# A change to a kernel

A Trainium2 kernel in Tile. Each change is traced through the code before it is run; then its result is given, and at the end why.

## The inputs

From the reference program:

~~~python
D_MODEL = 1024
BATCH = 1
SEQ = 512
DEPTH = 2
CHUNK = 64
D_A = D_MODEL // 2
S5_H = 16
S5_G = D_A // S5_H
S5_P = 64
DT_MIN = 1e-3
DT_MAX = 1e-1
D_B = D_MODEL - D_A
POOL_WINDOWS = (2, 4, 8, 16)
POOL_GROUPS = len(POOL_WINDOWS)
POOL_C = D_B // POOL_GROUPS
SB_HEADS = 16
SB_HEAD_DIM = D_MODEL // SB_HEADS
SB_BLOCK = 128
N_EXPERTS = 16
N_EXPERT_GROUPS = 4
EXPERTS_PER_GROUP = N_EXPERTS // N_EXPERT_GROUPS
TOP_K = 2
D_EXPERT = 512
PLE_DIM = 256
DEEPNORM_ALPHA = (2 * DEPTH) ** 0.25
DEEPNORM_BETA = (8 * DEPTH) ** -0.25
LN_EPS = 1e-5
N_EVEN = (DEPTH + 1) // 2
N_ODD = DEPTH // 2
kernel_name = 'hybrid_s5_pool_stickbreak_moe_trunk'
F32 = jnp.float32
~~~

The reference program's inputs, by name, type and shape:

~~~text
x: float32 [1, 512, 1024]
p: float32 [2, 1, 512, 256]
ab_w_in: float32 [1, 1024, 1024]
s5_lambda_re: float32 [1, 32, 64]
s5_lambda_im: float32 [1, 32, 64]
s5_log_dt: float32 [1, 32]
s5_b_re: float32 [1, 32, 64, 16]
s5_b_im: float32 [1, 32, 64, 16]
s5_c_re: float32 [1, 32, 16, 64]
s5_c_im: float32 [1, 32, 16, 64]
s5_d: float32 [1, 32, 16]
s5_w_glu: float32 [1, 512, 512]
pool_w: float32 [1, 4, 128, 128]
pool_scale: float32 [1, 512]
ab_w_out: float32 [1, 1024, 1024]
sb_w_qkv: float32 [1, 1024, 3072]
sb_w_out: float32 [1, 1024, 1024]
ln_mix_g: float32 [2, 1024]
ln_mix_b: float32 [2, 1024]
ln_ffn_g: float32 [2, 1024]
ln_ffn_b: float32 [2, 1024]
router_w: float32 [1024, 16]
router_bias: float32 [16]
moe_w1: float32 [2, 16, 1024, 512]
moe_w3: float32 [2, 16, 1024, 512]
moe_w2: float32 [2, 16, 512, 1024]
ple_w_proj: float32 [2, 256, 1024]
ple_w_gate: float32 [2, 1024, 1024]
~~~

## The kernel

This version passes the check below. Parts that the changes do not touch are left out, as marked.

~~~python
import math
from contextlib import ExitStack
import concourse.bass as bass
import concourse.tile as tile
from concourse import mybir
F32 = mybir.dt.float32
F32R = mybir.dt.float32r
BF = mybir.dt.bfloat16
I32 = mybir.dt.int32
AF = mybir.ActivationFunctionType
OP = mybir.AluOpType
AX = mybir.AxisListType
D = 1024
S = 512
NT = 4
KB = 8
ALPHA = 4.0 ** 0.25
EPS = 1e-5
NE = 16
NR = 17
RING = 6
NH = 5
GATES = (-1, 6, 9, 13)
NEG = -1e30
def dram(ap, offset, dims):
    return bass.AP(tensor=ap.tensor, offset=ap.offset + offset, ap=dims)
class Trunk:
    def __init__(self, ctx, tc, I, out, dbg=None, stop=99):
        self.tc, self.nc, self.I, self.out = tc, tc.nc, I, out
        self.dbgs = dbg or {}
        self.stop = stop
        self.cp = ctx.enter_context(tc.tile_pool(name="cp", bufs=1))
        self.sb = ctx.enter_context(tc.tile_pool(name="sb", bufs=1))
        self.ps = ctx.enter_context(tc.tile_pool(name="ps", bufs=1, space=bass.MemoryType.PSUM))
        self.dp = ctx.enter_context(tc.tile_pool(name="dp", bufs=1, space=bass.MemoryType.DRAM))
        self.queue = []
        self.loaded = 0
        self.used = 0
        self.raws = {}
    def dbg(self, name, ap):
        if name in self.dbgs:
            self.nc.sync.dma_start(self.dbgs[name], ap)
    def slot(self, name, dt=F32):
        return self.sb.tile([128, 2048], dt, tag="raw", bufs=NR, name=name)
    def half4(self, name, dt=F32):
        return self.sb.tile([128, 1024], dt, tag="h", bufs=NH, name=name)
    def bank(self, tag, name):
        return self.ps.tile([128, 512], F32, tag=tag, bufs={"A": 4, "B": 2, "T": 2}[tag], name=name)
    def half(self, name, part):
        return self.slot(f"{name}{part}", F32R).rearrange("p (k t) -> p k t", k=4)
    def xt_pair(self, name):
        return [self.half(name, a) for a in ("h0", "h1", "l0", "l1")]
    def op(self, X, kb, sl=slice(None)):
        return X[kb // 4][:, kb % 4, sl], X[2 + kb // 4][:, kb % 4, sl]
    def ring_pair(self, name):
        h = self.sb.tile([128, 1024], F32R, tag="wh", bufs=RING, name=name + "h")
        l = self.sb.tile([128, 1024], F32R, tag="wl", bufs=RING, name=name + "l")
        return h, l
    def split(self, hi, lo, src):
        self.nc.scalar.activation(hi, src, AF.Copy)
        self.nc.vector.tensor_tensor(lo, src, hi.bitcast(F32), op=OP.subtract)
    def mm3(self, out, s, m, first, last):
        t = self.nc.tensor
        t.matmul(out, s[0], m[0], start=first, stop=False)
        t.matmul(out, s[0], m[1], start=False, stop=False)
        t.matmul(out, s[1], m[0], start=False, stop=last)
    def plan(self, ap, k, n):
        self.queue.append((ap, k, n))
        return len(self.queue) - 1
    def prefetch(self, upto):
        while self.loaded < min(upto, len(self.queue)):
            ap, k, n = self.queue[self.loaded]
            t = self.slot(f"raw{self.loaded}")
            self.nc.sync.dma_start(t[:, :k * n].rearrange("p (k n) -> p k n", k=k),
                                   ap.rearrange("(k p) n -> p k n", p=128))
            self.raws[self.loaded] = t
            self.loaded += 1
    def weights(self, ahead):
        i = self.used
        self.prefetch(i + 1 + ahead)
        self.used += 1
        ap, k, n = self.queue[i]
        raw = self.raws.pop(i)
        kh = min(k, 1024 // n)
        out = []
        for a in range(0, k, kh):
            h, l = self.ring_pair(f"w{i}_{a}")
            self.split(h[:, :kh * n], l[:, :kh * n], raw[:, a * n:(a + kh) * n])
            h, l = (t[:, :kh * n].rearrange("p (k n) -> p k n", k=kh) for t in (h, l))
            out += [(h[:, q, :], l[:, q, :]) for q in range(kh)]
        return out
    def consts(self):
        nc, cp = self.nc, self.cp
        jp = self.slot("jp", I32)[:, :128]
        nc.gpsimd.iota(jp, pattern=[[1, 128]], base=0, channel_multiplier=-1)
        self.ident = cp.tile([128, 128], F32, name="ident")
        nc.vector.tensor_scalar(self.ident, jp, 0.0, None, op0=OP.is_equal)
        self.jp = jp
        self.mhalf = cp.tile([128, 1], F32, name="mhalf")
        nc.vector.memset(self.mhalf, -0.5)
    def late_consts(self):
        nc, cp, jp = self.nc, self.cp, self.jp
        self.tri = cp.tile([128, 128], BF, name="tri")
        nc.vector.tensor_scalar(self.tri, jp, -0.5, None, op0=OP.is_gt)
        self.ones = cp.tile([128, 128], BF, name="ones")
        nc.vector.memset(self.ones, 1.0)
        self.slotrow = cp.tile([128, 128], BF, name="slotrow")
        nc.gpsimd.iota(self.slotrow, pattern=[[1, 128]], base=1, channel_multiplier=0,
                       allow_small_or_imprecise_dtypes=True)
        self.identb = cp.tile([128, 128], BF, name="identb")
        nc.vector.tensor_scalar(self.identb, self.ident, -30000.0, None, op0=OP.mult)
        self.padv = cp.tile([128, 1], F32, name="padv")
        nc.gpsimd.iota(self.padv, pattern=[[1, 1]], base=6000, channel_multiplier=1,
                       allow_small_or_imprecise_dtypes=True)
        self.tokv = cp.tile([128, NT, 2], F32, name="tokv")
        nc.gpsimd.iota(self.tokv, pattern=[[256, NT], [1, 2]], base=1, channel_multiplier=2,
                       allow_small_or_imprecise_dtypes=True)
        self.w16 = cp.tile([128, 16], F32, name="w16")
        nc.gpsimd.iota(self.w16, pattern=[[-1, 16]], base=16, channel_multiplier=0,
                       allow_small_or_imprecise_dtypes=True)
        self.ii = cp.tile([32, 16], F32, name="ii")
        nc.vector.tensor_tensor(self.ii, self.ident[0:32, 0:16], self.ident[0:32, 16:32], op=OP.add)
        self.rbias = cp.tile([128, 16], F32, name="rbias")
        nc.gpsimd.dma_start(self.rbias, dram(self.I["router_bias"], 0, [[0, 128], [1, 16]]))
        self.icnt = cp.tile([128, 16], F32, name="icnt")
        nc.gpsimd.iota(self.icnt, pattern=[[1, 16]], base=1, channel_multiplier=0, allow_small_or_imprecise_dtypes=True)
        nc.vector.reciprocal(self.icnt, self.icnt)
    def transposes(self, xt, i, X):
        nc = self.nc
        for hf in range(2):
            p = self.bank("T", "pT")
            for k in range(4):
                kb = hf * 4 + k
                nc.tensor.transpose(p[:, k * 128:(k + 1) * 128], xt[:, kb * 128:(kb + 1) * 128], self.ident)
            sl = (slice(None), slice(None), slice(i * 128, (i + 1) * 128))
            self.split(X[hf][sl], X[2 + hf][sl], p.rearrange("p (k t) -> p k t", k=4))
    def load_x(self, src, name):
        out = []
        for a in range(2):
            t = self.slot(f"{name}{a}").rearrange("p (i d) -> p i d", i=2)
            for i in range(2):
                r = (2 * a + i) * 128
                self.nc.sync.dma_start(t[:, i, :], src[r:r + 128, :])
                out.append(t[:, i, :])
        return out
    def cmul(self, outr, outi, ar, ai, br, bi, t1, t2, conj=False):
        v = self.nc.vector
        v.tensor_tensor(t1, ar, br, op=OP.mult)
        v.tensor_tensor(t2, ai, bi, op=OP.mult)
        v.tensor_tensor(outr, t1, t2, op=OP.add if conj else OP.subtract)
        v.tensor_tensor(t1, ai, br, op=OP.mult)
        v.tensor_tensor(t2, ar, bi, op=OP.mult)
        v.tensor_tensor(outi, t1, t2, op=OP.subtract if conj else OP.add)
    def s5_load(self):
        nc, I = self.nc, self.I
# ... lines 156 to 162 left out
        ldt = self.cp.tile([16, 2], F32, name="ldt")
# ... lines 164 to 176 left out
        self.dsk = self.cp.tile([128, 4], F32, name="dsk")
        nc.scalar.dma_start(self.dsk, dram(I["s5_d"], 0, [[1, 128], [128, 4]]))
        self.psc = self.cp.tile([128, 4], F32, name="psc")
        nc.scalar.dma_start(self.psc, dram(I["pool_scale"], 0, [[1, 128], [128, 4]]))
    def s5_prep1(self):
# ... lines 182 to 186 left out
        def col():
            n[0] += 1
            return sm[:, n[0] - 1, :]
# ... lines 190 to 192 left out
        pT = self.bank("T", "pT")
# ... lines 194 to 216 left out
        L = sml[:, 1024:1312].rearrange("p (a l g) -> p a l g", a=2, l=9)
# ... lines 218 to 279 left out
        pt = self.slot("s5P").rearrange("p (a g c) -> p a g c", a=2, g=16)
# ... lines 281 to 296 left out
    def s5_prep3(self):
# ... lines 298 to 303 left out
        CT = self.bsl[:, 1024:1536].rearrange("p (a g h) -> p a g h", a=2, g=16)
# ... lines 305 to 307 left out
        M = [self.slot(f"s5M{a}").rearrange("p (g l h) -> p g l h", g=16, l=8) for a in range(2)]
# ... lines 309 to 319 left out
    def s5_prep4(self):
        nc, v = self.nc, self.nc.vector
        self.T = [self.slot(f"s5T{a}").rearrange("p (g x) -> p g x", g=16) for a in range(2)]
# ... lines 323 to 325 left out
        kd = self.dp.tile([16, 4096], F32, name="kd")
# ... lines 327 to 345 left out
    def mixer0(self):
        nc, I = self.nc, self.I
        v = nc.vector
        self.prefetch(1)
        xt = self.load_x(I["x"][0], "x0_")
# ... lines 351 to 358 left out
        U = self.slot("U").rearrange("p (g c) -> p g c", g=32)
        ud = self.dp.tile([512, 512], F32, name="ud")
        def win_block(w, o):
            p = self.bank("A", "pA")
            for kb in range(KB):
                s = tuple(t[:, o * 128:(o + 1) * 128] for t in w[kb])
                self.mm3(p, s, self.op(xp, kb), kb == 0, kb == KB - 1)
            return p
# ... lines 367 to 385 left out
        P = self.P
# ... lines 387 to 442 left out
        Y = self.slot("Ysb").rearrange("p (q j g h) -> p q j g h", q=2, j=8, g=8)
# ... lines 444 to 497 left out
        self.xt = self.load_x(I["x"][0], "x0r_")
        self.out_proj(cat, 0, (1, 0))
    def proj_x(self, ps, i, X, ws, order=range(KB)):
        ts = slice(i * 128, (i + 1) * 128)
        order = list(order)
        for kb in order:
            self.mm3(ps, self.op(X, kb, ts), ws[kb], kb == order[0], kb == order[-1])
    def mixer1(self):
        nc, v = self.nc, self.nc.vector
        gp = nc.gpsimd
        X = self.xt_pair("x2T")
# ... lines 509 to 511 left out
        st = [{}, {}]
        def vproj(hh):
            w = self.weights(1) + self.weights(1)
            vs = self.slot(f"v{hh}").rearrange("p (i d) -> p i d", i=NT)
            for i in range(NT):
                p = self.bank("A", "pA")
                self.proj_x(p, i, X, w)
                nc.scalar.activation(vs[:, i], p, AF.Copy)
            return vs
        def qkv():
            w = self.weights(1)
            Q = self.half("Q", "S")
# ... lines 524 to 533 left out
            H, L = self.half("K", "H"), self.half("K", "L")
# ... lines 535 to 547 left out
        def attend(hh, pg, vs, qk):
            Q, H, L = qk
# ... lines 550 to 596 left out
    def out_proj(self, cat, layer, khs):
        nc, v = self.nc, self.nc.vector
        xt = self.xt
        self.ln_setup("ln_mix", layer)
        self.st = st = self.cp.tile([128, NT, 12], F32, tag="st", bufs=2, name=f"st{layer}m")
        self.load_p(layer)
        self.split_p(layer)
        def finish(nh, i, ps):
            h = slice(nh * 512, (nh + 1) * 512)
            v.scalar_tensor_tensor(xt[i][:, h], xt[i][:, h], ALPHA, ps, op0=OP.mult, op1=OP.add)
            v.bn_stats(st[:, i, nh * 6:(nh + 1) * 6], xt[i][:, h])
        ps = [self.bank("A", "pA") for _ in range(NT)]
        for n, kh in enumerate(khs):
# ... lines 610 to 616 left out
        ws = {}
        for kh in khs:
            for k, w in enumerate(self.weights(4)):
                ws[kh * 4 + k] = w
        for i in range(NT):
            p = self.bank("A", "pA")
            self.proj_x(p, i, cat, ws, [kh * 4 + k for kh in khs for k in range(4)])
            finish(1, i, p)
            self.ln_finish(xt[i], st[:, i], f"{layer}m{i}")
    def load_p(self, layer):
        t = self.slot(f"pn{layer}")
        self.pn = t[:, :1024].rearrange("p (i d) -> p i d", i=NT)
        self.rraw = t[:, 1024:1024 + KB * 16].rearrange("p (k e) -> p k e", k=KB)
        self.nc.scalar.dma_start(self.rraw, self.I["router_w"].rearrange("(k p) e -> p k e", p=128))
        self.nc.scalar.dma_start(self.pn, self.I["p"][layer, 0].rearrange("(i p) d -> p i d", p=128))
    def split_p(self, layer):
        pT = self.slot(f"pT{layer}", F32R).rearrange("p (a k t) -> p a k t", a=2, k=2)
        for k in range(2):
            p = self.bank("T", "pT")
            for i in range(NT):
                self.nc.tensor.transpose(p[:, i * 128:(i + 1) * 128], self.pn[:, i, k * 128:(k + 1) * 128], self.ident)
            self.split(pT[:, 0, k, :], pT[:, 1, k, :], p)
        self.pT = pT
        self.rwa = self.half4("rwa", F32R)[:, :KB * 32].rearrange("p (k a e) -> p k a e", k=KB, a=2)
        self.split(self.rwa[:, :, 0, :], self.rwa[:, :, 1, :], self.rraw)
    def ln_setup(self, nm, layer):
        t = self.slot(f"{nm}{layer}").rearrange("p (a d) -> p a d", a=2)
        for a, s in enumerate("gb"):
            self.nc.gpsimd.dma_start(t[:, a, :], dram(self.I[f"{nm}_{s}"], layer * D, [[0, 128], [1, D]]))
        self.lng, self.lnb = t[:, 0, :], t[:, 1, :]
    def ln_finish(self, x, st, name):
        nc, v = self.nc, self.nc.vector
        mv = self.cp.tile([128, 4], F32, tag="mv", bufs=4, name="mv" + name)
        v.bn_aggr(mv[:, 0:2], st)
        v.tensor_scalar(mv[:, 2:3], mv[:, 1:2], EPS, None, op0=OP.add)
        nc.gpsimd.tensor_tensor(mv[:, 3:4], mv[:, 2:3], self.mhalf, op=OP.pow)
        v.scalar_tensor_tensor(x, x, mv[:, 0:1], self.lng, op0=OP.subtract, op1=OP.mult)
        v.scalar_tensor_tensor(x, x, mv[:, 3:4], self.lnb, op0=OP.mult, op1=OP.add)
    def route(self, X, layer):
        nc, v, cp = self.nc, self.nc.vector, self.cp
        rt = self.half4("rt")
        pr = self.bank("B", "pB")
        for kb in range(KB):
            nc.tensor.matmul(pr[:32], self.rwa[:, kb].rearrange("p a e -> p (a e)"), self.op(X, kb)[0],
                             start=(kb == 0), stop=False)
            nc.tensor.matmul(pr[:16], self.rwa[:, kb, 0], self.op(X, kb)[1],
                             start=False, stop=(kb == KB - 1))
        rs = rt[:32, 0:512]
        v.tensor_copy(rs, pr[:32])
        pl = self.bank("T", "pT")
        for i in range(NT):
            nc.tensor.matmul(pl[:, i * 16:(i + 1) * 16], rs[:, i * 128:(i + 1) * 128], self.ii, start=True, stop=True)
        off = [512]
        def f(*shape):
            n = 1
            for x in shape:
                n *= x
            o = off[0]
            off[0] += n
            names = "abc"[:len(shape)]
            ap = rt[:, o:o + n]
            if len(shape) > 1:
                pat = " ".join(names)
                ap = ap.rearrange(f"p ({pat}) -> p {pat}", **{c: x for c, x in zip(names, shape)})
            return ap
        sc, sel = f(NT, 16), f(NT, 16)
        nc.scalar.activation(sc, pl[:, :64].rearrange("p (a b) -> p a b", a=NT), AF.Sigmoid)
        v.tensor_tensor(sel, sc, self.rbias[:, None, :].to_broadcast([128, NT, 16]), op=OP.add)
        s4 = sel.rearrange("p a (g e) -> p (a g) e", g=4)
        mx, mn = f(16, 2), f(16, 2)
        v.tensor_tensor(mx, s4[:, :, 0:4:2], s4[:, :, 1:4:2], op=OP.max)
        v.tensor_tensor(mn, s4[:, :, 0:4:2], s4[:, :, 1:4:2], op=OP.min)
        t1, t2, t3 = f(NT, 4), f(NT, 4), f(NT, 4)
        fl = lambda ap: ap.rearrange("p a b -> p (a b)")
        v.tensor_tensor(fl(t1), mx[:, :, 0], mx[:, :, 1], op=OP.max)
        v.tensor_tensor(fl(t2), mx[:, :, 0], mx[:, :, 1], op=OP.min)
# ... lines 693 to 698 left out
        v.tensor_reduce(red, t1, AX.X, OP.max)
        v.tensor_tensor(t1, t1, red.to_broadcast(bc4), op=OP.is_equal)
        v.tensor_tensor(t1, t1, self.w16[:, None, 0:4].to_broadcast(bc4), op=OP.mult)
        v.tensor_reduce(red, t1, AX.X, OP.max)
        v.tensor_tensor(t1, t1, red.to_broadcast(bc4), op=OP.is_equal)
        v.tensor_scalar(t2, t1, -1.0, -NEG, op0=OP.add, op1=OP.mult)
        sm = f(NT, 16)
        ge = lambda ap: ap.rearrange("p a (g e) -> p (a g) e", g=4)
        b44 = [128, 16, 4]
        v.tensor_tensor(ge(sm), ge(sel), fl(t1)[:, :, None].to_broadcast(b44), op=OP.mult)
        v.tensor_tensor(ge(sm), ge(sm), fl(t2)[:, :, None].to_broadcast(b44), op=OP.add)
        m = f(2, NT, 16)
        e16 = f(NT, 16)
        for k in range(2):
            v.tensor_reduce(red, sm, AX.X, OP.max)
            v.tensor_tensor(e16, sm, red.to_broadcast(bc16), op=OP.is_equal)
            v.tensor_tensor(e16, e16, self.w16[:, None, :].to_broadcast(bc16), op=OP.mult)
            v.tensor_reduce(red, e16, AX.X, OP.max)
            v.tensor_tensor(m[:, k], e16, red.to_broadcast(bc16), op=OP.is_equal)
            if k == 0:
                v.scalar_tensor_tensor(sm, m[:, 0], 2 * NEG, sm, op0=OP.mult, op1=OP.add)
        mb = cp.tile([128, NT, 16], BF, tag="mb", bufs=1, name=f"mb{layer}")
        v.tensor_tensor(mb, m[:, 0], m[:, 1], op=OP.add)
        pp = self.bank("T", "pT")
        for i in range(NT):
            o = pp[:, i * 16:(i + 1) * 16]
            for q in range(i):
                nc.tensor.matmul(o, self.ones, mb[:, q, :], start=(q == 0), stop=False)
            nc.tensor.matmul(o, self.tri, mb[:, i, :], start=(i == 0), stop=True)
        for q in range(NT):
            nc.tensor.matmul(pp[:, 64:80], self.ones, mb[:, q, :], start=(q == 0), stop=(q == NT - 1))
        v.tensor_reduce(red[:, 0], pp[:, 64:80], AX.X, OP.max)
        self.flag = cp.tile([128, 1], I32, tag="flag", bufs=2, name=f"flag{layer}")
        v.tensor_scalar(self.flag, red[:, 0], 128.5, None, op0=OP.is_gt)
        keep = cp.tile([128, 2, NT, 17], F32, tag="keep", bufs=1, name=f"keep{layer}")
        pos = keep[:, :, :, 16:17]
        self.gates = gt = cp.tile([128, 3, NT, 1], F32, tag="gates", bufs=2, name=f"gates{layer}")
        for k in range(2):
            v.tensor_tensor(e16, m[:, k], pp[:, :64].rearrange("p (a b) -> p a b", a=NT), op=OP.mult)
            v.tensor_reduce(pos[:, k], e16, AX.X, OP.add)
        self.pos = pos
        self.val = val = keep[:, :, :, :16]
        for k in range(2):
            v.tensor_tensor(val[:, k], m[:, k], self.tokv[:, :, k:k + 1].to_broadcast(bc16), op=OP.mult)
        self.ix, self.iy = self.lists(0, f"{layer}")
        for k in range(2):
            v.tensor_tensor(e16, m[:, k], sc, op=OP.mult)
            v.tensor_reduce(gt[:, k], e16, AX.X, OP.add)
        v.tensor_tensor(gt[:, 2], gt[:, 0], gt[:, 1], op=OP.add)
        v.reciprocal(gt[:, 2], gt[:, 2])
        for k in range(2):
            v.tensor_tensor(gt[:, k], gt[:, k], gt[:, 2], op=OP.mult)
    def lists(self, base, name, oh=None, pl=None):
        nc, v, cp = self.nc, self.nc.vector, self.cp
        pos = self.pos
        if base:
            pos = cp.tile([128, 2, NT, 1], F32, tag="pos", bufs=1, name="pos" + name)
            v.tensor_scalar(pos, self.pos, -float(base), None, op0=OP.add)
        oh = (self.half4("oh") if oh is None else oh).rearrange("p (x s) -> p x s", x=8)
        pl = self.bank("T", "pT") if pl is None else pl
        for k in range(2):
            for i in range(NT):
                x = k * NT + i
                v.tensor_scalar(oh[:, x], self.slotrow, pos[:, k, i], None, op0=OP.is_equal)
                nc.tensor.matmul(pl[:, :16], oh[:, x], self.val[:, k, i], start=(x == 0), stop=(x == 2 * NT - 1))
        ix = cp.tile([128, 16], I32, tag="ix", bufs=2, name="ix" + name)
        iy = cp.tile([128, 16], I32, tag="iy", bufs=2, name="iy" + name)
        pf = cp.tile([128, 16], F32, tag="pf", bufs=1, name="pf" + name)
        v.tensor_scalar(pf, pl[:, :16], 0.5, self.padv, op0=OP.is_lt, op1=OP.mult)
        v.scalar_tensor_tensor(iy, pl[:, :16], -1.0, pf, op0=OP.add, op1=OP.add)
        v.tensor_scalar(ix, iy, 1, None, op0=OP.logical_shift_right)
        return ix, iy
    def ffn(self, layer, last):
        nc, v = self.nc, self.nc.vector
        xt = self.xt
        X = self.xt_pair(f"x{layer}T")
        xd = self.dp.tile([S, D], F32, name=f"xd{layer}")
        yd = self.dp.tile([2 * S, D], F32, name=f"yd{layer}")
        pT = self.pT
        xgs = self.slot(f"xg{layer}").rearrange("p (a d) -> p a d", a=2)
        nc.gpsimd.memset(xgs, 0.0)
        for i in range(NT):
            nc.gpsimd.dma_start(xd[i * 128:(i + 1) * 128, :], xt[i])
            self.transposes(xt[i], i, X)
        self.prefetch(self.used + 2 * GATES.count(-1) + 7)
        self.route(X, layer)
        def gather(e):
            nc.gpsimd.indirect_dma_start(
                out=xgs[:, e % 2, :], out_offset=None, in_=xd[:, :],
                in_offset=bass.IndirectOffsetOnAxis(ap=self.ix[:, e:e + 1], axis=0),
                bounds_check=S - 1, oob_is_err=False)
        gather(0)
        gather(1)
        def ple(p, i, w):
            ts = slice(i * 128, (i + 1) * 128)
            for k in range(2):
                self.mm3(p, (pT[:, 0, k, ts], pT[:, 1, k, ts]), w[k], k == 0, k == 1)
        LA = 6
        def gate(c):
            w = self.weights(LA)
            wp = self.weights(LA)
            cs = slice(c * 256, (c + 1) * 256)
            for b in range(2):
                p = self.bank("A" if c < ng else "B", "pG").rearrange("p (i n) -> p i n", i=2)
                for i in range(2):
                    self.proj_x(p[:, i], 2 * b + i, X, w)
                sg = self.half4("sg")[:, :512].rearrange("p (i n) -> p i n", i=2)
                nc.scalar.activation(sg, p, AF.Sigmoid)
                p = self.bank("B", "pB").rearrange("p (i n) -> p i n", i=2)
                for i in range(2):
                    ple(p[:, i], 2 * b + i, wp)
                v.tensor_tensor(sg, sg, p, op=OP.mult)
                for i in range(2):
                    x = xt[2 * b + i][:, cs]
                    v.scalar_tensor_tensor(x, x, ALPHA, sg[:, i], op0=OP.mult, op1=OP.add)
        ng = GATES.count(-1)
        for c in range(ng):
            gate(c)
        def load_g(e):
            g = self.slot(f"g{layer}_{e}", F32R).rearrange("p (a k t) -> p a k t", a=2, k=KB)
            for hf in range(2):
                p = self.bank("T", "pT")
                for k in range(4):
                    kb = hf * 4 + k
                    nc.tensor.transpose(p[:, k * 128:(k + 1) * 128], xgs[:, e % 2, kb * 128:(kb + 1) * 128], self.ident)
                ks = slice(hf * 4, hf * 4 + 4)
                self.split(g[:, 0, ks], g[:, 1, ks], p.rearrange("p (k t) -> p k t", k=4))
            if e + 2 < NE:
                gather(e + 2)
            return g
        def up(g, hh, kh):
            for a in range(2):
                w = self.weights(LA)
                for k in range(4):
                    kb = kh * 4 + k
                    self.mm3(hh[a], (g[:, 0, kb], g[:, 1, kb]), w[k], kb == 0, kb == KB - 1)
        def act(hh):
            sg = self.half4("sg")[:, :512]
            nc.scalar.activation(sg, hh[0], AF.Silu)
            v.tensor_tensor(sg, sg, hh[1], op=OP.mult)
            return sg
        def down(e, sg):
            sT = self.half4("sT", F32R).rearrange("p (a k t) -> p a k t", a=2, k=4)
            p = self.bank("T", "pT")
            for k in range(4):
                nc.tensor.transpose(p[:, k * 128:(k + 1) * 128], sg[:, k * 128:(k + 1) * 128], self.ident)
            self.split(sT[:, 0], sT[:, 1], p.rearrange("p (k t) -> p k t", k=4))
            ysb = self.half4("ysb")
            for nh in range(2):
                w = self.weights(LA)
                py = self.bank("B", "pB")
                for k in range(4):
                    self.mm3(py, (sT[:, 0, k], sT[:, 1, k]), w[k], k == 0, k == 3)
                nc.scalar.activation(ysb[:, nh * 512:(nh + 1) * 512], py, AF.Copy)
            nc.gpsimd.indirect_dma_start(
                out=yd[:, :], out_offset=bass.IndirectOffsetOnAxis(ap=self.iy[:, e:e + 1], axis=0),
                in_=ysb, in_offset=None, bounds_check=2 * S - 1, oob_is_err=False)
        g = load_g(0)
        hh = [self.bank("A", "pA"), self.bank("A", "pA")]
        up(g, hh, 0)
        gn = load_g(1)
        up(g, hh, 1)
        for e in range(NE):
            LA = 6 if e <= GATES[-1] else 10
            sg = act(hh)
            if e + 1 < NE:
                hn = [self.bank("A", "pA"), self.bank("A", "pA")]
                up(gn, hn, 0)
                hh = hn
            down(e, sg)
            if e in GATES:
                gate(GATES.index(e))
            if e + 1 < NE:
                g = gn
                if e + 2 < NE:
                    gn = load_g(e + 2)
                up(g, hh, 1)
        self.overflow(layer, xd, yd)
        self.ln_setup("ln_ffn", layer)
        st = self.cp.tile([128, NT, 12], F32, tag="st", bufs=2, name=f"st{layer}f")
        for i in range(NT):
            yt = self.slot(f"yt{layer}")
            nc.gpsimd.dma_start(yt, yd[i * 256:(i + 1) * 256, :].rearrange("(p a) d -> p (a d)", a=2))
            for k in range(2):
                v.scalar_tensor_tensor(xt[i], yt[:, k * D:(k + 1) * D], self.gates[:, k, i], xt[i],
                                       op0=OP.mult, op1=OP.add)
            for nh in range(2):
                v.bn_stats(st[:, i, nh * 6:(nh + 1) * 6], xt[i][:, nh * 512:(nh + 1) * 512])
            self.ln_finish(xt[i], st[:, i], f"{layer}f{i}")
            if last:
                nc.gpsimd.dma_start(self.out[i * 128:(i + 1) * 128, :], xt[i])
    def overflow(self, layer, xd, yd):
        nc, v, I = self.nc, self.nc.vector, self.I
        rv = nc.values_load(self.flag[0:1, 0:1], min_val=0, max_val=1,
                            skip_runtime_bounds_check_because="a comparison gives 0 or 1")
        with self.tc.If(rv > 0):
            xs = self.slot("xs").rearrange("p (k t) -> p k t", k=16)
            xo = self.slot("xo")
            xo, yo = xo[:, :D], xo[:, D:]
            wb = [self.slot(f"wo{a}") for a in range(2)]
            so = self.half4("so")[:, :512]
            id2 = self.sb.tile([128, 2], I32, tag="id2", bufs=1, name="id2")
            hh = [self.bank("A", "pA"), self.bank("A", "pA")]
            pt = self.bank("T", "pT")
            py = self.bank("B", "pB")
            nc.gpsimd.memset(xo, 0.0)
            for kk in range(1, NT):
                ix, iy = self.lists(kk * 128, f"o{layer}_{kk}", wb[0][:, :1024], pt)
                ld = self.dp.tile([128, 32], I32, name=f"ld{layer}_{kk}")
                nc.gpsimd.dma_start(ld[:, :16], ix)
                nc.gpsimd.dma_start(ld[:, 16:], iy)
                with self.tc.For_i(0, NE) as e:
                    for a in range(2):
                        nc.gpsimd.dma_start(id2[:, a:a + 1], ld[:, bass.ds(e + 16 * a, 1)])
                    nc.gpsimd.indirect_dma_start(
                        out=xo, out_offset=None, in_=xd[:, :],
                        in_offset=bass.IndirectOffsetOnAxis(ap=id2[:, 0:1], axis=0),
                        bounds_check=S - 1, oob_is_err=False)
                    for hf in range(2):
                        for k in range(4):
                            kb = hf * 4 + k
                            nc.tensor.transpose(pt[:, k * 128:(k + 1) * 128], xo[:, kb * 128:(kb + 1) * 128], self.ident)
                        v.tensor_copy(xs[:, hf * 4:hf * 4 + 4, :], pt.rearrange("p (k t) -> p k t", k=4))
                    for a, nm in enumerate(("moe_w1", "moe_w3")):
                        for kh in range(2):
                            w = wb[kh].rearrange("p (k n) -> p k n", k=4)
                            nc.sync.dma_start(w, I[nm][layer, bass.ds(e, 1), kh * 512:(kh + 1) * 512, :].rearrange(
                                "o (k p) n -> p (o k) n", p=128))
                            for k in range(4):
                                kb = kh * 4 + k
                                nc.tensor.matmul(hh[a], xs[:, kb, :], w[:, k, :], start=(kb == 0), stop=(kb == KB - 1))
                    nc.scalar.activation(so, hh[0], AF.Sigmoid)
                    v.tensor_tensor(so, so, hh[0], op=OP.mult)
                    v.tensor_tensor(so, so, hh[1], op=OP.mult)
                    for k in range(4):
                        nc.tensor.transpose(pt[:, k * 128:(k + 1) * 128], so[:, k * 128:(k + 1) * 128], self.ident)
                    v.tensor_copy(xs[:, 8:12, :], pt.rearrange("p (k t) -> p k t", k=4))
                    for nh in range(2):
                        w = wb[nh].rearrange("p (k n) -> p k n", k=4)
                        nc.sync.dma_start(w, I["moe_w2"][layer, bass.ds(e, 1), :, nh * 512:(nh + 1) * 512].rearrange(
                            "o (k p) n -> p (o k) n", p=128))
                        for k in range(4):
                            nc.tensor.matmul(py, xs[:, 8 + k, :], w[:, k, :], start=(k == 0), stop=(k == 3))
                        v.tensor_copy(yo[:, nh * 512:(nh + 1) * 512], py)
                    nc.gpsimd.indirect_dma_start(
                        out=yd[:, :], out_offset=bass.IndirectOffsetOnAxis(ap=id2[:, 1:2], axis=0),
                        in_=yo, in_offset=None, bounds_check=2 * S - 1, oob_is_err=False)
    def plan_mixer0(self):
        I = self.I
        win = I["ab_w_in"][0]
        for c in range(4):
            self.plan(win[:, c * 256:(c + 1) * 256], 8, 256)
        self.plan(I["s5_w_glu"][0], 4, 512)
        self.plan(I["pool_w"][0].rearrange("g c d -> (g c) d"), 4, 128)
        self.plan_out(I["ab_w_out"][0], (1, 0))
    def plan_out(self, wo, khs):
        for nh in range(2):
            for kh in khs:
                self.plan(wo[kh * 512:(kh + 1) * 512, nh * 512:(nh + 1) * 512], 4, 512)
    def plan_mixer1(self):
        wq = self.I["sb_w_qkv"][0]
        def v(hh):
            for kh in range(2):
                self.plan(wq[kh * 512:(kh + 1) * 512, 2048 + hh * 512:2048 + (hh + 1) * 512], 4, 512)
        def qk(hh, pg):
            for a in range(2):
                c = a * 1024 + hh * 512 + pg * 256
                self.plan(wq[:, c:c + 256], 8, 256)
        v(0)
# ... lines 968 to 973 left out
    def plan_ffn(self, layer):
        I = self.I
        wg = I["ple_w_gate"][layer]
        wp = I["ple_w_proj"][layer]
        def gate(c):
            self.plan(wg[:, c * 256:(c + 1) * 256], 8, 256)
            self.plan(wp[:, c * 256:(c + 1) * 256], 2, 256)
        def up(e, kh):
            for n in ("moe_w1", "moe_w3"):
                self.plan(I[n][layer, e, kh * 512:(kh + 1) * 512, :], 4, 512)
        for c in range(GATES.count(-1)):
            gate(c)
        up(0, 0)
        up(0, 1)
        for e in range(NE):
            if e + 1 < NE:
                up(e + 1, 0)
            for nh in range(2):
                self.plan(I["moe_w2"][layer, e, :, nh * 512:(nh + 1) * 512], 4, 512)
            if e in GATES:
                gate(GATES.index(e))
            if e + 1 < NE:
                up(e + 1, 1)
    def build(self):
        nc = self.nc
        self.consts()
        if self.stop == 10:
            self.plan_ffn(0)
            self.late_consts()
            self.xt = self.load_x(self.I["x"][0], "xq")
            self.load_p(0)
            self.split_p(0)
            self.ffn(0, True)
            return
        if self.stop == 20:
            self.plan_mixer1()
            self.late_consts()
            self.xt = self.load_x(self.I["x"][0], "xq")
            self.mixer1()
            for i in range(NT):
                nc.sync.dma_start(self.out[i * 128:(i + 1) * 128, :], self.xt[i])
            return
        self.plan_mixer0()
        if self.stop > 30:
# ... lines 1018 to 1021 left out
        if "x1" in self.dbgs:
            for i in range(NT):
                nc.sync.dma_start(self.dbgs["x1"][i * 128:(i + 1) * 128, :], self.xt[i])
            return
        self.ffn(0, False)
        self.mixer1()
        self.ffn(1, True)
def trunk(tc, I, out, dbg=None, stop=99):
    with ExitStack() as ctx:
        Trunk(ctx, tc, I, out, dbg, stop).build()
_INS = ['x', 'p', 'ab_w_in', 's5_lambda_re', 's5_lambda_im', 's5_log_dt', 's5_b_re', 's5_b_im', 's5_c_re', 's5_c_im',
        's5_d', 's5_w_glu', 'pool_w', 'pool_scale', 'ab_w_out', 'sb_w_qkv', 'sb_w_out', 'ln_mix_g', 'ln_mix_b',
        'ln_ffn_g', 'ln_ffn_b', 'router_w', 'router_bias', 'moe_w1', 'moe_w3', 'moe_w2', 'ple_w_proj', 'ple_w_gate']
def kernel(**inputs):
    import numpy as _np
    import concourse.bacc as _bacc
    from concourse.bass_utils import run_bass_kernel_spmd as _run
    nc = _bacc.Bacc("TRN2", target_bir_lowering=False, num_devices=1)
    arrays, aps = {}, {}
    for name in _INS:
        a = _np.ascontiguousarray(inputs[name])
        arrays[f"in_{name}_dram"] = a
        aps[name] = nc.dram_tensor(f"in_{name}_dram", a.shape, mybir.dt.from_np(a.dtype), kind="ExternalInput").ap()
    out = nc.dram_tensor("out_0_dram", (1, S, D), F32, kind="ExternalOutput").ap()
    with tile.TileContext(nc) as tc:
        trunk(tc, aps, out[0])
    r = _run(nc, [arrays], core_ids=[0])
    return r.results[0]["out_0_dram"]
~~~

## The check

Each version is built for the chip and then run in the instruction-level simulator with its race detector on. The run must end, and the outputs must be finite and agree with the reference within bounds. A version can fail by a data race, a semaphore race, a deadlock, NaN or inf, wrong values, a read of memory that it has not written, or a refusal by the build. The simulator fills memory that was never written with NaN and refuses most reads of bytes that still belong to an earlier tile. Tile gives a tile its slot at its first write; tiles of one tag take their slots in the order in which the code first writes them, while other ready work may be reordered; a deadlock over slots is found when the kernel is built.

## Change 1, to the kernel above

~~~diff
--- before.py
+++ after.py
@@ -20,7 +20,8 @@
 NR = 17
 RING = 6
 NH = 5
-GATES = (-1, 6, 9, 13)
+GATES = (-1, 5, 9, 14)
+OVER = 11
 NEG = -1e30
 def dram(ap, offset, dims):
     return bass.AP(tensor=ap.tensor, offset=ap.offset + offset, ap=dims)
@@ -787,7 +788,12 @@
                 out=xgs[:, e % 2, :], out_offset=None, in_=xd[:, :],
                 in_offset=bass.IndirectOffsetOnAxis(ap=self.ix[:, e:e + 1], axis=0),
                 bounds_check=S - 1, oob_is_err=False)
+        def scatter(e, src):
+            nc.gpsimd.indirect_dma_start(
+                out=yd[:, :], out_offset=bass.IndirectOffsetOnAxis(ap=self.iy[:, e:e + 1], axis=0),
+                in_=src, in_offset=None, bounds_check=2 * S - 1, oob_is_err=False)
         gather(0)
+        scatter(NE - 1, xgs[:, 1, :])
         gather(1)
         def ple(p, i, w):
             ts = slice(i * 128, (i + 1) * 128)
@@ -837,73 +843,101 @@
             nc.scalar.activation(sg, hh[0], AF.Silu)
             v.tensor_tensor(sg, sg, hh[1], op=OP.mult)
             return sg
-        def down(e, sg):
+        def down(sg):
             sT = self.half4("sT", F32R).rearrange("p (a k t) -> p a k t", a=2, k=4)
             p = self.bank("T", "pT")
             for k in range(4):
                 nc.tensor.transpose(p[:, k * 128:(k + 1) * 128], sg[:, k * 128:(k + 1) * 128], self.ident)
             self.split(sT[:, 0], sT[:, 1], p.rearrange("p (k t) -> p k t", k=4))
-            ysb = self.half4("ysb")
             for nh in range(2):
                 w = self.weights(LA)
                 py = self.bank("B", "pB")
                 for k in range(4):
                     self.mm3(py, (sT[:, 0, k], sT[:, 1, k]), w[k], k == 0, k == 3)
-                nc.scalar.activation(ysb[:, nh * 512:(nh + 1) * 512], py, AF.Copy)
-            nc.gpsimd.indirect_dma_start(
-                out=yd[:, :], out_offset=bass.IndirectOffsetOnAxis(ap=self.iy[:, e:e + 1], axis=0),
-                in_=ysb, in_offset=None, bounds_check=2 * S - 1, oob_is_err=False)
+                yield slice(nh * 512, (nh + 1) * 512), py
         g = load_g(0)
         hh = [self.bank("A", "pA"), self.bank("A", "pA")]
         up(g, hh, 0)
         gn = load_g(1)
         up(g, hh, 1)
-        for e in range(NE):
-            LA = 6 if e <= GATES[-1] else 10
+        for e in range(NE - 1):
+            LA = 3 if e in (OVER - 1, OVER) else 6 if e <= GATES[-1] else 10
             sg = act(hh)
-            if e + 1 < NE:
-                hn = [self.bank("A", "pA"), self.bank("A", "pA")]
-                up(gn, hn, 0)
-                hh = hn
-            down(e, sg)
+            hh = [self.bank("A", "pA"), self.bank("A", "pA")]
+            up(gn, hh, 0)
+            ysb = self.half4("ysb")
+            for h, py in down(sg):
+                nc.scalar.activation(ysb[:, h], py, AF.Copy)
+            scatter(e, ysb)
+            if e == OVER:
+                self.overflow(layer, xd, yd)
+            if e == NE - 3:
+                oht = self.last_onehot()
+                self.ln_setup("ln_ffn", layer)
             if e in GATES:
                 gate(GATES.index(e))
-            if e + 1 < NE:
-                g = gn
-                if e + 2 < NE:
-                    gn = load_g(e + 2)
-                up(g, hh, 1)
-        self.overflow(layer, xd, yd)
-        self.ln_setup("ln_ffn", layer)
+            g = gn
+            if e + 2 < NE:
+                gn = load_g(e + 2)
+            up(g, hh, 1)
+        yts = []
+        for i in range(NT):
+            yt = self.slot(f"yt{layer}_{i}")
+            nc.sync.dma_start(yt, yd[i * 256:(i + 1) * 256, :].rearrange("(p a) d -> p (a d)", a=2))
+            yts.append(yt)
+        yl = self.slot(f"yl{layer}", F32R).rearrange("p (a d) -> p a d", a=2)
+        for h, py in down(act(hh)):
+            self.split(yl[:, 0, h], yl[:, 1, h], py)
+        for i in range(NT):
+            for k in range(2):
+                v.scalar_tensor_tensor(xt[i], yts[i][:, k * D:(k + 1) * D], self.gates[:, k, i], xt[i],
+                                       op0=OP.mult, op1=OP.add)
         st = self.cp.tile([128, NT, 12], F32, tag="st", bufs=2, name=f"st{layer}f")
         for i in range(NT):
-            yt = self.slot(f"yt{layer}")
-            nc.gpsimd.dma_start(yt, yd[i * 256:(i + 1) * 256, :].rearrange("(p a) d -> p (a d)", a=2))
-            for k in range(2):
-                v.scalar_tensor_tensor(xt[i], yt[:, k * D:(k + 1) * D], self.gates[:, k, i], xt[i],
-                                       op0=OP.mult, op1=OP.add)
             for nh in range(2):
-                v.bn_stats(st[:, i, nh * 6:(nh + 1) * 6], xt[i][:, nh * 512:(nh + 1) * 512])
+                h = slice(nh * 512, (nh + 1) * 512)
+                p = self.bank("A", "pA")
+                for a in range(2):
+                    nc.tensor.matmul(p, oht[:, i * 128:(i + 1) * 128], yl[:, a, h], start=(a == 0), stop=(a == 1))
+                v.scalar_tensor_tensor(xt[i][:, h], p, self.gl[:, i], xt[i][:, h], op0=OP.mult, op1=OP.add)
+                v.bn_stats(st[:, i, nh * 6:(nh + 1) * 6], xt[i][:, h])
             self.ln_finish(xt[i], st[:, i], f"{layer}f{i}")
             if last:
-                nc.gpsimd.dma_start(self.out[i * 128:(i + 1) * 128, :], xt[i])
+                nc.sync.dma_start(self.out[i * 128:(i + 1) * 128, :], xt[i])
+    def last_onehot(self):
+        nc, v = self.nc, self.nc.vector
+        sel = self.cp.tile([128, 3, NT, 1], F32, tag="sel", bufs=1, name="sel")
+        v.tensor_scalar(sel[:, 0:2], self.val[:, :, :, NE - 1:NE], 0.5, None, op0=OP.is_gt)
+        oh = self.half4("ohl").rearrange("p (x s) -> p x s", x=8)
+        p = self.bank("T", "pT")
+        for i in range(NT):
+            for k in range(2):
+                o = oh[:, 2 * i + k]
+                v.tensor_scalar(o, self.slotrow, self.pos[:, k, i], sel[:, k, i], op0=OP.is_equal, op1=OP.mult)
+                nc.tensor.matmul(p[:, i * 128:(i + 1) * 128], o, self.ident, start=(k == 0), stop=(k == 1))
+        oht = self.slot("oht", F32R)[:, :512]
+        nc.scalar.activation(oht, p, AF.Copy)
+        self.gl = gl = self.cp.tile([128, NT, 1], F32, tag="gl", bufs=1, name="gl")
+        v.tensor_tensor(sel[:, 0:2], sel[:, 0:2], self.gates[:, 0:2], op=OP.mult)
+        v.tensor_tensor(gl, sel[:, 0], sel[:, 1], op=OP.add)
+        return oht
     def overflow(self, layer, xd, yd):
         nc, v, I = self.nc, self.nc.vector, self.I
         rv = nc.values_load(self.flag[0:1, 0:1], min_val=0, max_val=1,
                             skip_runtime_bounds_check_because="a comparison gives 0 or 1")
         with self.tc.If(rv > 0):
-            xs = self.slot("xs").rearrange("p (k t) -> p k t", k=16)
+            xs = self.slot("xs")
+            xs, so = xs[:, :1536].rearrange("p (k t) -> p k t", k=12), xs[:, 1536:]
             xo = self.slot("xo")
             xo, yo = xo[:, :D], xo[:, D:]
-            wb = [self.slot(f"wo{a}") for a in range(2)]
-            so = self.half4("so")[:, :512]
+            wb = self.slot("wo")
             id2 = self.sb.tile([128, 2], I32, tag="id2", bufs=1, name="id2")
             hh = [self.bank("A", "pA"), self.bank("A", "pA")]
             pt = self.bank("T", "pT")
             py = self.bank("B", "pB")
             nc.gpsimd.memset(xo, 0.0)
             for kk in range(1, NT):
-                ix, iy = self.lists(kk * 128, f"o{layer}_{kk}", wb[0][:, :1024], pt)
+                ix, iy = self.lists(kk * 128, f"o{layer}_{kk}", wb[:, :1024], pt)
                 ld = self.dp.tile([128, 32], I32, name=f"ld{layer}_{kk}")
                 nc.gpsimd.dma_start(ld[:, :16], ix)
                 nc.gpsimd.dma_start(ld[:, 16:], iy)
@@ -921,7 +955,7 @@
                         v.tensor_copy(xs[:, hf * 4:hf * 4 + 4, :], pt.rearrange("p (k t) -> p k t", k=4))
                     for a, nm in enumerate(("moe_w1", "moe_w3")):
                         for kh in range(2):
-                            w = wb[kh].rearrange("p (k n) -> p k n", k=4)
+                            w = wb.rearrange("p (k n) -> p k n", k=4)
                             nc.sync.dma_start(w, I[nm][layer, bass.ds(e, 1), kh * 512:(kh + 1) * 512, :].rearrange(
                                 "o (k p) n -> p (o k) n", p=128))
                             for k in range(4):
@@ -934,7 +968,7 @@
                         nc.tensor.transpose(pt[:, k * 128:(k + 1) * 128], so[:, k * 128:(k + 1) * 128], self.ident)
                     v.tensor_copy(xs[:, 8:12, :], pt.rearrange("p (k t) -> p k t", k=4))
                     for nh in range(2):
-                        w = wb[nh].rearrange("p (k n) -> p k n", k=4)
+                        w = wb.rearrange("p (k n) -> p k n", k=4)
                         nc.sync.dma_start(w, I["moe_w2"][layer, bass.ds(e, 1), :, nh * 512:(nh + 1) * 512].rearrange(
                             "o (k p) n -> p (o k) n", p=128))
                         for k in range(4):
~~~

### Trace

1. The diff, hunk by hunk.
- Constants: `GATES = (-1, 5, 9, 14)` and `OVER = 11`.
- `scatter(e, src)` is factored out, and `scatter(NE - 1, xgs[:, 1, :])` is placed between `gather(0)` and `gather(1)`. It touches yd, xgs and iy.
- `down` becomes a generator that yields PSUM tag B banks. The loop runs e = 0..14, with `LA` 3 at e = 10 and 11. Overflow moves to e = 11, and one-hot plus `ln_setup` to e = 13.
- The tail has four `yt` slots read on sync, `yl` in F32R, and a matmul with `oht` into tag A. `out` goes on sync.
- `last_onehot` is new: cp tiles `sel` and `gl`, one "h" tile, one "T" bank, one raw slot.
- Overflow: `xs` shrinks to 12 blocks with `so` behind it, and `wb` is one slot.

2. Do weights still match the plan? `plan_ffn` emits, for each e, up(e+1,0), two w2, the gate if e is in GATES, then up(e+1,1). For e = 0 the code runs `up(gn, hh, 0)`, two `self.weights(LA)` inside `down`, no gate, then `up(g, hh, 1)`. e = 5 adds gate(1). e = 14 runs up(15,0), w2(14), gate(3), up(15,1). After the loop, `down(act(hh))` takes the two w2 of expert 15, as planned last. The generator fetches weights in iteration order, with nothing between. It matches.

3. Are all rows of yd written before the `yts` reads? Row 2t+k comes from `tokv` = 1 + 2p + 256i + k, minus 1. Experts 0..14 are scattered in the loop. Expert 15's first 128 rows get `xgs[:, 1, :]`, zeroed by `nc.gpsimd.memset(xgs, 0.0)` and not yet gathered into. Padded entries get an index of at least 5999, above `bounds_check=2 * S - 1`. Rows at positions above 128, expert 15's included, come from overflow. So every row is written. `gather(1)` overwrites the source of the zero scatter, but both are tile accesses, and the dependency tracking orders them.

4. Does overflow at e = 11 clash with a later scatter? Its lists use positions minus 128·kk, so its rows differ from those of scatter(12..14). All name `yd[:, :]`, so they are ordered anyway. It reads xd, written before `route`. `gather(15)` comes later from `load_g(13)` and does not touch xd's contents.

5. `self.ix` and `self.iy` are still needed after overflow (gather(15), scatter(12..14)), yet `lists` allocates tags ix and iy (bufs=2) three times inside. Does this exhaust them? self.ix holds one slot, and kk=1 takes the other. kk=1's last reader is `nc.gpsimd.dma_start(ld[:, :16], ix)`, so the slot frees for kk=2 and then kk=3. Slots come from a free pool, not a strict rotation: raw slots of xt stay held while hundreds of weight tiles pass through that tag. Tags pf and pos with bufs=1 already recycle inside the same If. Closed.

6. PSUM at e = 11. The new `hh` pair has its kh=0 half accumulated and is open: 2 banks of A. The old pair was read by `act`. Overflow takes 2 more, total 4 = bufs. `pt` takes 1 of 2 T and `py` 1 of 2 B. The open groups sit in banks of their own, so the Trainium skill's "PSUM — Partial Sum Buffer" rule that `first_mm` clears only its own bank leaves their bits alone.

7. Raw slots (17) at overflow: xt 2, X 4, pT 1, xgs 1, g12 1 = 9. `LA` = 3 began at e = 10, so ten weights calls drained the lookahead from 6 to 3: 12. With xs, xo, wo: 15. This fits.

8. Raw slots at e = 13. The 9 (with g14) plus 6 ahead = 15; `oht` 16, ln 17. Then `load_g(15)` is the 18th. Is that a cycle? The oldest weights ahead, r0 and r1, serve up(14,1). Their splits need ring slots and then g14 and hh, but not g15 and no new raw tile, and later prefetches come after g15 in code order. So r0's split frees a slot for g15. Then 12 held plus r2..r5 plus one new = 17; the next new one can take the slot of xgs, last read by the transposes of `load_g(15)`, or that of g14, whose matmuls need only r0 and r1. No cycle.

9. e = 14: xt 2, X 4, pT, g15, oht, ln = 10, plus 7 raws = 17 while gate(3) runs. Tail: xt 2, oht, ln, yts 4 = 8, plus 7 raws, plus `yl` = 16. Fits. `LA` stays 6 there, since 14 <= `GATES[-1]`.

10. The "h" tag has 5. At e = 13, sg, sT and ysb are followed by `ohl`, all short-lived. Overflow no longer takes one.

11. One-hot maths. `o` is [token, slot], slot values 1..128 against `pos`, times `sel`. The matmul gives o.T @ ident = [slot, token]; k = 0 and 1 accumulate in one 128-column region, closed before the next region starts. `oht.T @ yl` gives [token, h]. `gl` is the gate of whichever k chose expert 15. A token beyond position 128 has a zero column, and its yd row holds the overflow result; the others have zero in yd. No double count.

12. Could zero times NaN enter? Unused slots of xgs hold zeros or old gathered rows, finite, so `yl` is finite. Both `yl` halves are written for both h slices before the matmuls. `sel[:, 2]` is never written and never read.

13. Operand legality. `split` from py has one PSUM input on VectorE. The final `scalar_tensor_tensor` has p in PSUM and xt in SBUF, one PSUM input, and `self.gl[:, i]` is [128,1]. Two pointer scalars, `pos` and `sel`, share one dtype (F32 here), as the skill's scalar-operand page requires. F32R operands pair with F32R, and `o` with `ident` in F32. GpSimd gets no PSUM operand.

14. Overflow's buffers: 12·128 = 1536 columns, `so` = 512. `xs[:, 8:12]` stays inside. `wb` is written by `lists`, then by each DMA. Each reload waits for the matmuls that read it.

15. SBUF space. raw 17·8192 = 139264; h 5·4096 = 20480; rings 12·4096 = 49152: total 208896 of about 212,800, leaving about 3,900. Visible small tiles padded to 32 bytes: ident, mhalf, four BF tiles, padv, tokv = 1632; w16, ii, rbias, icnt 256; ldt, dsk, psc 96; st 384; mv 128; mb 128; flag 64; keep 544; gates 128; pos 32; ix and iy 256; pf 64; id2 32 = 3744. New: sel 64 and gl 32, giving 3840, so about 100 bytes remain. Small tiles in left-out lines (s5_load, mixer1) are unseen, so this closes only for the printed lines.

16. Weighing. No printed line yields a fault. The riskiest new access is the read of yd rows of expert 15 by `yts`, closed by `scatter(NE - 1, xgs[:, 1, :])` after the memset. The tightest resource is the raw tag at `load_g(15)`, closed by the split of r0. The remaining doubts are the SBUF margin of about 100 bytes and slot handling around the moved If. The forecast is a pass.

Verdict before the run: it passes the check (chance of passing: 76 in 100).

### Result

The version deadlocked.

~~~text
DeadlockException: Deadlock detected!
Tile iyo0_1_4290 (needed by I-4261, BassTileConditionalBlock from kernel.py::928) is waiting for a slot of tag 'iy' of pool 'cp' (bufs=2); only 1 of that tag's slots is held (by iy0_1678), but this control-flow block can't start until as many are free as its body uses.
If the tiles on a line above must be live at the same time, raise bufs= for their tag or give some of them another tag.
  line 1080, in kernel: with tile.TileContext(nc) as tc:
~~~

## Trying a fix

The message says that `iyo0_1` in the conditional block cannot get its tag `iy` (bufs=2) while `iy0` holds one slot, because the block needs all the slots its body uses free at its start. `lists` writes three `iy` tiles in the body, for `kk` 1, 2 and 3, so the body evidently uses both slots. Calling `self.overflow` at `e == OVER` set this off: `scatter` still reads `self.iy` for experts 12 to 14, and those come after the block, so `iy0` cannot be released. Tag `ix` has the same slip, through `gather(15)`. The body needs slots that no outer tile holds. Raising `bufs` could let the body use more too, so its lists get tags of their own. One slot per tag keeps four 64-byte slots in all.

~~~diff
--- before.py
+++ after.py
@@ -763,6 +763,6 @@
                 v.tensor_scalar(oh[:, x], self.slotrow, pos[:, k, i], None, op0=OP.is_equal)
                 nc.tensor.matmul(pl[:, :16], oh[:, x], self.val[:, k, i], start=(x == 0), stop=(x == 2 * NT - 1))
-        ix = cp.tile([128, 16], I32, tag="ix", bufs=2, name="ix" + name)
-        iy = cp.tile([128, 16], I32, tag="iy", bufs=2, name="iy" + name)
+        ix = cp.tile([128, 16], I32, tag="ixo" if base else "ix", bufs=1, name="ix" + name)
+        iy = cp.tile([128, 16], I32, tag="iyo" if base else "iy", bufs=1, name="iy" + name)
         pf = cp.tile([128, 16], F32, tag="pf", bufs=1, name="pf" + name)
         v.tensor_scalar(pf, pl[:, :16], 0.5, self.padv, op0=OP.is_lt, op1=OP.mult)
~~~

The block now uses one slot each of `ixo` and `iyo`, which nothing outside holds. Within it, each `kk` releases them once the copies into `ld` are done, as `pf` and `pos` already do. `ix0` and `iy0` end long before layer 1's lists. The byte total stays the same. At the block, raw needs 3 beside 12 and A needs 2 beside 2. A fault hidden in the crowded raw tag at experts 13 and 14 remains the main risk. Chance of passing: 80 in 100.

The patched version passed the check.

The run confirms that separate list tags clear the deadlock and that no second fault was hidden in the raw tag; the patched version was not run on a chip. The patch cures the fault and keeps the early overflow. It gives up the second slot. The split of `ix` and both cuts to `bufs=1` were not tested alone. One pair of list tiles made in `overflow` and reused for every `kk` is another possible cure.

## Why change 1 failed

Tile schedules an If as a discrete unit, so what its body uses of a tag must be free of outer tiles before it starts. A tile with a read that has to stay behind the block, and cannot be reordered ahead of it, cannot be released before it, however well the body recycles. In the passing kernel `self.overflow(layer, xd, yd)` followed the whole expert loop, when the last gather and scatter had already let the outer lists go.

On a chip. The build stops while the instructions are being ordered, so no program exists and nothing reaches a chip.

The trace in hindsight. Step 5 failed. It asked the right question about `ix` and `iy`, then closed on "the slot frees for kk=2 and then kk=3", assuming that an If body may start with one free slot and recycle it. Its support, that raw slots pass many weight tiles, comes from straight-line code, where no block has to be scheduled as a unit. The case of `pf` and `pos` showed only that one tag may serve several tiles inside the body, with no live tile outside it.

The printed code gave the counts beforehand: three tiles of each list tag in the body, two slots, and outer lists read by a later gather and later scatters. Steps 6 and 7 did compare the block's demand with the tiles live across it, for PSUM and raw slots, and their counts hold. The patched version adds nothing to the sum of step 15.

Step 16 said that no printed line yields a fault and named the raw tag as tightest; the list tags stopped the build. Its doubt about slot handling around the moved If was the right one, but it was not followed up.

To carry over. When a `tc.If` block moves to a point where outer tiles are still needed later, compare, tag by tag, the slots that its body uses with those left free by tiles live across it. Do not count on recycling inside the body to lower the number of slots that must be free before the block starts.
